# A change to a kernel

A Trainium2 kernel in raw Bass. Each change is traced through the code before it is run; then its result is given, and at the end why.

## The inputs

From the reference program:

~~~python
D_MODEL = 1024
BATCH = 1
SEQ = 256
DEPTH = 2
N_MIXERS = 2
N_META = 16
RMS_EPS = 1e-6
RET_HEADS = 4
RET_QK_DIM = D_MODEL // RET_HEADS
RET_V_DIM = 2 * D_MODEL // RET_HEADS
RET_CHUNK = 128
ROPE_BASE = 10000.0
LRU_WIDTH = D_MODEL
LRU_BLOCKS = 4
LRU_BLOCK_W = LRU_WIDTH // LRU_BLOCKS
LRU_C = 8.0
LRU_CONV_W = 4
LRU_CONV_LEFT = 2
FFN_HIDDEN = 3 * D_MODEL
FFN_CONV_W = 3
FFN_CONV_LEFT = 1
N_RET = (DEPTH + 1) // 2
N_LRU = DEPTH // 2
kernel_name = "hybrid_retention_rglru_convffn_encoder"
_drawn_inputs = setup_inputs
def setup_inputs(seed: int = 0) -> dict:
    key = jax.random.key(seed)
    ks = jax.random.split(key, 20)
    D, R, F, NB, bw = D_MODEL, LRU_WIDTH, FFN_HIDDEN, LRU_BLOCKS, LRU_BLOCK_W
    nrm = jax.random.normal
    a0 = jax.random.uniform(ks[12], (N_LRU, 2, R), jnp.float32, 0.9, 0.999)
    p = a0 ** (1.0 / LRU_C)
    lam = jnp.log(p) - jnp.log1p(-p)
    return {
        "x": nrm(ks[0], (BATCH, SEQ, D), jnp.float32),
        "meta_tokens": nrm(ks[1], (N_META, D), jnp.float32),
        "norm_gains": 1.0 + 0.05 * nrm(ks[2], (DEPTH, 4, D), jnp.float32),
        "ret_w_in": nrm(ks[3], (N_RET, D, 6 * D), jnp.float32) * D ** -0.5,
        "ret_w_out": nrm(ks[4], (N_RET, 2 * D, D), jnp.float32) * (2 * D) ** -0.5,
        "lru_w_in": nrm(ks[5], (N_LRU, D, 2 * R), jnp.float32) * D ** -0.5,
        "lru_conv_w": nrm(ks[6], (N_LRU, LRU_CONV_W, R), jnp.float32) * LRU_CONV_W ** -0.5,
        "lru_conv_b": 0.01 * nrm(ks[7], (N_LRU, R), jnp.float32),
        "lru_w_a": nrm(ks[8], (N_LRU, 2, NB, bw, bw), jnp.float32) * bw ** -0.5,
        "lru_b_a": 0.01 * nrm(ks[9], (N_LRU, 2, R), jnp.float32),
        "lru_w_i": nrm(ks[10], (N_LRU, 2, NB, bw, bw), jnp.float32) * bw ** -0.5,
        "lru_b_i": 0.01 * nrm(ks[11], (N_LRU, 2, R), jnp.float32),
        "lru_lambda": lam,
        "lru_w_out": nrm(ks[13], (N_LRU, R, D), jnp.float32) * R ** -0.5,
        "ffn_w_in": nrm(ks[14], (DEPTH, D, 2 * F), jnp.float32) * D ** -0.5,
        "ffn_conv_w": nrm(ks[15], (DEPTH, FFN_CONV_W, 2 * F), jnp.float32) * FFN_CONV_W ** -0.5,
        "ffn_conv_b": 0.01 * nrm(ks[16], (DEPTH, 2 * F), jnp.float32),
        "ffn_w_out": nrm(ks[17], (DEPTH, F, D), jnp.float32) * F ** -0.5,
    }
def setup_inputs(seed=0):
    import zlib
    import numpy as np
    out = dict(_drawn_inputs(seed))
    spreads = {}
    factors = {'lru_b_a': 45.412, 'lru_b_i': 27.139, 'ffn_conv_b': 3.056}
    for name, (base, spread) in spreads.items():
        noise = np.random.default_rng([zlib.crc32(name.encode()), seed]).standard_normal(out[name].shape)
        drawn = base * np.exp(spread * noise) if base else spread * noise
        out[name] = __import__('jax').numpy.asarray(drawn.astype(out[name].dtype))
    for name, factor in factors.items():
        out[name] = (out[name] * factor).astype(out[name].dtype)
    return out
~~~

## The kernel

This version passes the check below. Parts that the changes do not touch are left out, as marked.

~~~python
from contextlib import ExitStack
import concourse.bass as bass
from concourse import mybir
import numpy as np
F32 = mybir.dt.float32
F16 = mybir.dt.float16
ALU = mybir.AluOpType
ACTF = mybir.ActivationFunctionType
AX_X = mybir.AxisListType.X
P = 128
BANK = 512
EPS = 1e-6
W_SCALE = 2.0 ** 6
A_SCALE = 2.0 ** 4
UNSCALE = 1.0 / (W_SCALE * A_SCALE)
D = 1024
# ... lines 17 to 19 left out
DT = D // P
HEADS = 4
FFN = 3 * D
FT = FFN // P
# ... lines 24 to 29 left out
KC = 8
CW = 512
SUB = 4
RET_IN = [3 * h for h in range(HEADS)]
RET_OUT = 3 * HEADS
FFN_CHUNKS = 2 * FFN // CW
FFN_OUT_K = FFN // (KC * P)
FFN0_IN = RET_OUT + 4
FFN0_OUT = FFN0_IN + FFN_CHUNKS
FFN0_OUT_AT = [FFN0_OUT, FFN0_OUT + 1, FFN0_OUT + 2, FFN0_OUT + 5, FFN0_OUT + 7, FFN0_OUT + 9]
GW0, GW1, XR0, XR1 = FFN0_OUT + 3, FFN0_OUT + 4, FFN0_OUT + 6, FFN0_OUT + 8
GT1, GT0, LRU_OUT = range(FFN0_OUT + 10, FFN0_OUT + 13)
FFN1_IN = LRU_OUT + 2
FFN1_OUT = FFN1_IN + FFN_CHUNKS
CHUNKS = FFN1_OUT + 2 * FFN_OUT_K
PE_ORDER = (list(range(FFN0_OUT)) + FFN0_OUT_AT + [XR0, XR1, GT0, GT1, LRU_OUT, LRU_OUT + 1]
            + list(range(FFN1_IN, CHUNKS)))
RANK = {c: n for n, c in enumerate(PE_ORDER)}
RING = [c for c in PE_ORDER if c not in (FFN0_IN + 1, XR0, XR1, GT0, LRU_OUT + 1, FFN1_IN + 1)]
RING_RANK = {c: n for n, c in enumerate(RING)}
def ffn_out(layer, n):
    return FFN1_OUT + n if layer else FFN0_OUT_AT[n]
def used(c, q=SUB - 1):
    return SUB * RANK[c] + q + 1
# ... lines 54 to 60 left out
def freed(c, q):
    return used(before(c), SUB - 1 if before(c) in STAGGERED else q)
# ... lines 63 to 67 left out
Y_FFN = [HEADS, HEADS + FFN_CHUNKS + 4]
Y_LRU = HEADS + FFN_CHUNKS
# ... lines 70 to 74 left out
def ffn_first(layer):
    return 0 if layer == 0 else T0_LRU_OUT
def build(nc, tokens, gain_cols, gains, lru_pars, ffn_pars, ret_w_in, ret_w_out, lru_w_in, lru_w_a, lru_w_i, lru_w_out,
          ffn_w_in, ffn_w_out, ident, rope, decay, out):
    ctx = ExitStack()
    with ctx:
        def sb(name, shape, dt=F32):
            return ctx.enter_context(nc.sbuf_tensor(name, shape, dt))
        def sem(name):
            return ctx.enter_context(nc.semaphore(name))
        stage = [sb(f"stage{s}", [P, KC, CW]) for s in range(2)]
# ... lines 86 to 109 left out
        cpar = sb("cpar", [P, 2, FFN_CHUNKS, 16])
# ... lines 111 to 171 left out
        elsewhere = {GW0: (gw_hi[0], gw_lo[0]), GW1: (gw_hi[1], gw_lo[1]), XR0: (tail16, work16[:, 0:KC * CW]),
                     FFN0_IN + 1: third, XR1: third, FFN1_IN + 1: third,
                     GT0: (y_hi_flat[:, 0:KC * CW], y_lo_flat[:, 0:KC * CW]), LRU_OUT + 1: (gw_hi[1], gw_lo[1])}
# ... lines 175 to 200 left out
        def tap_col(layer, j, tap, n):
            return cpar[:, layer, j, tap * 4 + n:tap * 4 + n + 1]
# ... lines 203 to 211 left out
        w_landed = [[sem(f"w_landed{s}_{j}") for j in range(2)] for s in range(2)]
        whi_made = sem("whi_made")
        wlo_made = sem("wlo_made")
        w_used = sem("w_used")
# ... lines 216 to 220 left out
        lam_exp = sem("lam_exp")
        eps_set = sem("eps_set")
        warm_set = sem("warm_set")
        ident_landed = sem("ident_landed")
        m_sq = sem("m_sq")
        m_scaled = sem("m_scaled")
        m_sq_b = sem("m_sq_b")
# ... lines 228 to 233 stand in the diff
        sum_m = sem("sum_m")
        ms_up = sem("ms_up")
        rs_est = sem("rs_est")
        rs_made = sem("rs_made")
        ahi_made = sem("ahi_made")
        alo_made = sem("alo_made")
        rope_scaled = sem("rope_scaled")
# ... lines 241 to 298 left out
        def landed(c):
            gates = sum(g <= c and g % 2 == c % 2 for g in (GW0, GW1))
            return 32 * (c // 2 + 1) + 32 * gates
        def flat(w, c, q):
            return w[c % 2][:, 2 * q:2 * q + 2, :].rearrange("p a b -> p (a b)")
        def part(low, c, q):
            if c in elsewhere:
                return elsewhere[c][low][:, 2 * CW * q:2 * CW * (q + 1)]
            return (w_hi, w_lo)[low][RING_RANK[c] % 2][:, 2 * q:2 * q + 2, :].rearrange("p a b -> p (a b)")
        def weights(c):
# ... lines 309 to 314 stand in the diff
            def load(c, pieces, i=0, halves=(0, 1)):
# ... lines 316 to 322 stand in the diff
            def rows(w, k0, half):
                k = k0 + half * KC // 2
                return w.rearrange("(k p) n -> p k n", p=P)[:, k:k + KC // 2, :]
            def half_slot(c, half):
                return stage[c % 2][:, half * KC // 2:(half + 1) * KC // 2, :]
            def load_plain(c, w, k0, n0):
                load(c, lambda half: [(half_slot(c, half), rows(w, k0, half)[:, :, n0:n0 + CW])])
            def load_pair(c, w, n0, n1, i=0, halves=(0, 1)):
                def columns(half, n):
                    return rows(w, 0, half)[:, :, n:n + CW // 2] if isinstance(i, int) and i == 0 else \
                        rows(w, 0, half)[:, :, bass.ds(i * CW + n, CW // 2)]
                load(c, lambda half: [(half_slot(c, half)[:, :, 0:CW // 2], columns(half, n0)),
                                      (half_slot(c, half)[:, :, CW // 2:CW], columns(half, n1))], i, halves)
# ... lines 336 to 344 left out
            def first_rows(k0, n):
                return [(stage[0][:, k0:k0 + n, side * 2 * P:(side + 1) * 2 * P],
                         wi.rearrange("(k p) n -> p k n", p=P)[:, k0:k0 + n, side * D:side * D + 2 * P]) for side in range(2)]
            def load_tokens(n):
                dt, count = TOKEN_LOADS[n]
                sp.dma_start(hT[:, dt:dt + count, :], tokens[:, dt:dt + count, :]).then_inc(x_landed[n], 16)
            for k0, count, signal in ((0, 1, first_landed[0]), (1, 1, first_landed[1]), (2, 2, w_landed[0][0]),
                                      (4, 2, first_landed[2]), (6, 2, w_landed[0][1])):
                if k0 >= 2:
                    load_tokens(k0 // 2 + 1)
                for dst, src in first_rows(k0, count):
                    sp.dma_start(dst, src).then_inc(signal, 16)
            for h in range(HEADS):
                if h:
                    load_pair(RET_IN[h], wi, h * 2 * P, D + h * 2 * P)
                load_plain(RET_IN[h] + 1, wi, 0, 2 * D + h * HEAD_V)
                if h == 0:
                    sp.dma_start(rope_sb[:], rope).then_inc(table_landed, 16)
                    sp.dma_start(ident_sb[:], ident).then_inc(ident_landed, 16)
                    sp.dma_start(par[:], lru_pars).then_inc(par_landed, 16)
                    sp.dma_start(cpar[:], ffn_pars).then_inc(par_landed, 16)
                    sp.dma_start(decay_sb, decay).then_inc(table_landed, 16)
                load_plain(RET_IN[h] + 2, wi, 0, 4 * D + h * HEAD_V)
# ... lines 368 to 374 stand in the diff
                    load_plain(ffn_out(layer, n), ffn_w_out[layer], (n % FFN_OUT_K) * KC,
                               n // FFN_OUT_K * CW)
                    if (layer, n) == (0, FFN_OUT_K - 1):
                        load_gates(GW0, 0)
                        load_gates(GW1, 2)
                    elif (layer, n) == (0, FFN_OUT_K):
                        load_plain(XR0, lru_w_in[0], 0, D)
                    elif (layer, n) == (0, FFN_OUT_K + 1):
# ... lines 383 to 386 left out
            for n in range(2):
                def pieces(half):
                    k = 4 * n + 2 * half
                    rows_k = lru_w_out[0].rearrange("(k p) n -> p k n", p=P)[:, k:k + 2, :]
                    to = half_slot(LRU_OUT + n, half)
                    return [(to[:, 2 * m:2 * m + 2, :], rows_k[:, :, m * CW:(m + 1) * CW]) for m in range(2)]
                load(LRU_OUT + n, pieces)
            load_ffn(1, FFN1_IN)
            sp.wait_ge(h_new, 3 * DT)
            sp.dma_start(g_row, gains[1, 3, :].partition_broadcast(P)).then_inc(g_row_landed, 16)
            sp.wait_ge(blocks_made, 2)
            for f in range(4):
                for r in range(4):
                    for tt in range(2):
                        to = h_rows[r * 32:(r + 1) * 32, tt, :].rearrange("p (d g j) -> p d g j", g=4, j=32)
                        t0 = tt * P + r * 32
                        sp.dma_start(to[:, :, f, :], h_blocks[f * 32:(f + 1) * 32, :, t0:t0 + 32]).then_inc(rows_landed, 16)
            for b in range(4):
                sp.wait_ge(fin_out, b + 1)
                tt, half = b // 2, b % 2
                sp.dma_start(out[0, tt * P:(tt + 1) * P, half * BANK:(half + 1) * BANK],
                             fin[:, tt, half * BANK:(half + 1) * BANK]).then_inc(stored, 16)
            sp.wait_ge(stored, 64)
        @block.scalar
        def _(act):
            def prep(c, q, i=0):
                if (c, q) == (0, 2):
                    act.wait_ge(first_landed[2], 32)
                else:
                    act.wait_ge(w_landed[c % 2][q // 2], landed(c) + 32 * i)
                if c in (GW0, GW1):
                    act.wait_ge(fylo_made, FFN_CHUNKS)
                elif c == GT0:
                    act.wait_ge(w_used, used(ffn_out(0, 2 * FFN_OUT_K - 2)))
                elif c == XR1:
                    act.wait_ge(w_used, used(FFN0_IN + 1))
                elif c == FFN1_IN + 1:
                    act.wait_ge(w_used, used(XR1))
                elif c == LRU_OUT + 1:
# ... lines 426 to 432 stand in the diff
                    act.wait_ge(rs_made, n - 1)
                act.activation(rs0[:, t0:T], ps[:, bank, t0:T], ACTF.Abs_reciprocal_sqrt,
                               bias=eps_sb[:, 0:1]).then_inc(rs_est, 1)
            def load_estimate_table():
                act.activation(est_warm[:], eps_sb[:], ACTF.Abs_reciprocal_sqrt)
            def high(i, dt, t0):
                act.activation(a_hi[:, dt, t0:T], hT[:, dt, t0:T], ACTF.Copy,
                               scale=gain(2 * i, dt)).then_inc(ahi_made, 1)
# ... lines 441 to 447 left out
            def norm_tokens():
                for dt in range(DT):
                    act.wait_ge(x_landed[TOKEN_LOAD_OF[dt]], 16)
                    high(0, dt, 0)
                    if dt < 2:
                        act.wait_ge(first_landed[dt], 32)
                        act.activation(w_hi[0][:, dt, :], stage[0][:, dt, :], ACTF.Copy,
                                       scale=W_SCALE).then_inc(whi_made if dt else first_high, 1)
# ... lines 456 to 468 left out
            def out_square(c, i, half, n, t0, q=SUB - 1):
                if c == LRU_OUT + 1 and n < 3:
                    act.wait_ge(bank_up, 3 * half + n + 1)
                elif n == 0 or half == 1 or c == LRU_OUT + 1:
                    act.wait_ge(w_used, used(c, n if c in STAGGERED else q))
                bank = FULL[i] if i < 2 else (X, Y)[half]
                act.activation(sq[:, half * 4 + n, t0:T], ps[:, bank + n, t0:T], ACTF.Square,
                               scale=UNSCALE).then_inc(m_sq, 1)
            def out_squares(c, i, half, t0, q=SUB - 1):
                for n in range(4):
                    out_square(c, i, half, n, t0, q)
            def part_square(c, i, part, n):
                if part == 0:
                    act.wait_ge(part_up, 4 * i + n + 1)
                else:
                    act.wait_ge(w_used, used(c, n))
                act.activation(sq[:, 4 + n, PARTS[part]], part_out(i, part, n), ACTF.Square,
                               scale=UNSCALE).then_inc(m_sq_b if part else m_sq, 1)
            def part_scale(i, part, n):
                act.activation(mT[:, 4 + n, PARTS[part]], part_out(i, part, n), ACTF.Copy,
                               scale=gain(2 * i + 1, 4 + n)).then_inc(m_part, 1)
            def part_high(i, part, pair):
                act.wait_ge(h_new, i * DT + 4 * part + pair + 1)
                for dt in (2 * pair, 2 * pair + 1):
                    last = act.activation(a_hi[:, dt, PARTS[part]], hT[:, dt, PARTS[part]], ACTF.Copy,
                                          scale=gain(2 * i + 2, dt))
# ... lines 495 to 533 left out
            for q in range(SUB - 1):
# ... lines 535 to 537 left out
            def head_y(h):
                act.wait_ge(y_raw, h + 1)
                act.activation(y_hi[:, 4 * h:4 * h + 4, :], oT, ACTF.Copy).then_inc(yhi_made, 1)
            for h in range(HEADS):
                c = RET_IN[h]
                def qk_high(x):
                    act.wait_ge(rot_done, 2 * h + x + 1)
                    act.activation(halves(qk_hi, x), halves(rotq, x), ACTF.Copy).then_inc(qkhi_made, 1)
# ... lines 546 to 564 left out
                act.activation(s_hi[:, 0:2, :], sT[:, 0:2, :], ACTF.Copy)
                if h == 0:
                    act.wait_ge(zeroed, 2)
                act.activation(s_hi[R_LO:R_LO + META, 2, :], sT[0:META, 2, :], ACTF.Copy)
                act.activation(s_hi[0:META, 2, :], sT[0:META, 2, :], ACTF.Copy).then_inc(shi_made, 1)
# ... lines 570 to 572 left out
                for n, (_, m) in enumerate(TOK_TILES):
                    act.activation(vs[0:m, n, :], ps[0:m, Y + n, :], ACTF.Copy, scale=-0.5 * UNSCALE * A_SCALE,
# ... lines 575 to 584 left out
                for q in range(1, SUB):
# ... lines 586 to 590 left out
                for n in range(4):
                    act.activation(oT[:, n, :], ps[:, Y + n, 0:T], ACTF.Copy, scale=1.0 / A_SCALE ** 2)
                for n in range(4):
                    last = act.activation(osq[:, n, :], ps[:, Y + n, 0:T], ACTF.Square,
                                          scale=1.0 / A_SCALE ** 2)
                last.then_inc(o_sq, 1)
                act.wait_ge(g_out, h + 1)
                act.activation(gT, gT, ACTF.Silu, scale=-0.5 * UNSCALE).then_inc(g_silu, 1)
                for q in range(SUB):
                    prep(c + 4, q)
                if h == 0:
# ... lines 602 to 604 left out
                    act.activation(lam[:, 1, :], lam[:, 0, :], ACTF.Exp, scale=-1.0).then_inc(lam_exp, 1)
# ... lines 606 to 608 left out
            for q in range(SUB):
                prep(c + 2, q)
            out_squares(c + 1, 0, 0, 0)
            for n in (3, 4):
                for q in range(SUB):
                    prep(c + n, q)
            join_parts(c + 3, 0, {n: (FFN0_IN + 1, n) for n in range(SUB)})
# ... lines 616 to 618 left out
            def ffn_chunk(layer, first_in, j):
                t0 = ffn_first(layer)
                b, c = j % 2, first_in + j
                n0 = layer * FFN_CHUNKS + j
# ... lines 623 to 625 left out
                for n in range(4):
                    last = act.activation(u_cv[b][:, n, t0:T], u_in[b][:, n, t0:T], ACTF.Identity,
                                          scale=tap_col(layer, j, 1, n), bias=tap_col(layer, j, 3, n))
                last.then_inc(mid_tap, 1)
                for n in range(4):
                    last = act.activation(u_left[:, n, t0:T - 1], u_in[b][:, n, t0:T - 1], ACTF.Copy,
                                          scale=tap_col(layer, j, 0, n))
# ... lines 633 to 642 left out
                act.activation(y_hi[:, 2 * j:2 * j + 2, t0:T], u_y[b][:, :, t0:T], ACTF.Copy).then_inc(yhi_made, 1)
                prep(c + 3, 1)
            def ffn_in(layer, first_in):
                for j in range(FFN_CHUNKS):
                    ffn_chunk(layer, first_in, j)
            ffn_in(0, FFN0_IN)
            for c in range(FFN0_OUT + 2, GT1 + 1):
                if c == ffn_out(0, 2 * FFN_OUT_K - 2):
                    out_squares(ffn_out(0, FFN_OUT_K - 1), 1, 0, 0)
                for q in range(SUB):
                    if (c, q) not in ((FFN0_OUT + 2, 0), (FFN0_OUT + 2, 1)):
                        prep(c, q)
# ... lines 655 to 662 stand in the diff
                for n in tiles:
                    j = 4 * k + n
                    act.activation(xc[:, j, :], x_raw[k][:, n, :], ACTF.Identity, scale=lpar(LC, LRU_LEFT * DT + j),
                                   bias=lpar(LB, j)).then_inc(x_mid, 1)
            def x_high(k, pair):
                act.wait_ge(x_conv, 2 * k + pair + 1)
                act.activation(xc_hi[k][:, 2 * pair:2 * pair + 2, :], xc[:, 4 * k + 2 * pair:4 * k + 2 * pair + 2, :],
                               ACTF.Copy).then_inc(xhi_made, 1)
            def gates(n):
                blk, d, s = n // 2, n % 2, GATE_SET[n]
                act.wait_ge(gates_up, n + 1)
                for to, base, first in ((lr, LBA, s), (li, LBI, s + 2)):
                    for m in range(2):
                        last = act.activation(to[blk][:, d, m, :], ps[:, first + m, 0:T], ACTF.Tanh,
                                              scale=UNSCALE / 2, bias=lpar(base, d * DT + 2 * blk + m))
# ... lines 678 to 680 left out
            def block_exps(blk):
# ... lines 682 to 684 left out
                for d, m, j in pairs_of(blk):
                    last = act.activation(la[blk][:, d, m, :], lr[blk][:, d, m, :], ACTF.Exp,
                                          scale=spc[:, 1, j:j + 1], bias=spc[:, 1, j:j + 1])
                last.then_inc(exps, 1)
            def block_tanhs(blk):
                act.wait_ge(exps, blk + 1)
                for d, m, j in pairs_of(blk):
                    last = act.activation(lr[blk][:, d, m, :], lr[blk][:, d, m, :], ACTF.Tanh,
                                          scale=spc[:, 0, j:j + 1], bias=spc[:, 0, j:j + 1])
# ... lines 694 to 697 left out
            def block_decay(blk):
                act.wait_ge(q_made, blk + 1)
                act.wait_ge(scanned, 2)
                act.activation(a_late[blk], la[blk], ACTF.Copy, scale=-1.0, bias=1.0).then_inc(a_made, 1)
            def gate_gelu(k):
                act.wait_ge(gt_out, k + 1)
                act.activation(ggel[k][:, :, T0_LRU_OUT:T], ggel[k][:, :, T0_LRU_OUT:T], ACTF.Gelu_apprx_tanh,
                               scale=-0.5 * UNSCALE).then_inc(gt_gelu, 1)
            def lru_y(blk):
                act.wait_ge(ly_raw, blk + 1)
                act.activation(y_hi[:, 2 * blk:2 * blk + 2, T0_LRU_OUT:T],
# ... lines 709 to 717 stand in the diff
            x_middle(1, (2, 3))
            gates(1)
            gates(2)
            block_exps(0)
            x_high(1, 0)
            x_high(1, 1)
            block_tanhs(0)
# ... lines 725 to 743 left out
            prep(LRU_OUT + 1, 0)
            gate_gelu(1)
            prep(LRU_OUT + 1, 1)
            lru_y(2)
            block_decay(3)
            prep(LRU_OUT + 1, 2)
            prep(LRU_OUT + 1, 3)
            for q in range(SUB - 1):
                prep(LRU_OUT + 2, q)
            lru_y(3)
            load_estimate_table()
            prep(LRU_OUT + 2, 3)
            def out_scaled(half, n):
                act.activation(mT[:, half * 4 + n, T0_LRU_OUT:T], ps[:, (X, Y)[half] + n, T0_LRU_OUT:T], ACTF.Copy,
                               scale=gain(5, half * 4 + n)).then_inc(m_part, 1)
            out_squares(LRU_OUT + 1, 2, 0, T0_LRU_OUT, 2)
            out_scaled(0, 0)
            out_scaled(0, 1)
            out_square(LRU_OUT + 1, 2, 1, 0, T0_LRU_OUT)
            out_scaled(0, 2)
            out_square(LRU_OUT + 1, 2, 1, 1, T0_LRU_OUT)
            out_scaled(0, 3)
            out_square(LRU_OUT + 1, 2, 1, 2, T0_LRU_OUT)
            out_square(LRU_OUT + 1, 2, 1, 3, T0_LRU_OUT)
# ... lines 768 to 777 left out
            def fin_square(bank, cols, total, n_before):
                if n_before:
                    act.wait_ge(fin_sum, n_before)
                act.activation(fin_sq[:, cols], ps[:, bank, cols], ACTF.Square, scale=UNSCALE,
                               accum_out=total).then_inc(fin_sum, 1)
            def fin_estimate(tt, total, base, n_sum, n_base):
                act.wait_ge(fin_sum, n_sum)
                act.wait_ge(fin_base, n_base)
                act.activation(fin_s[:, 3, tt:tt + 1], total, ACTF.Abs_reciprocal_sqrt, scale=1.0 / D,
                               bias=base).then_inc(fin_est, 1)
            ffn_in(1, FFN1_IN)
            for n in range(2 * FFN_OUT_K):
                c = FFN1_OUT + n
                if c + 2 < CHUNKS:
                    for q in range(SUB):
# ... lines 793 to 796 left out
                if n == FFN_OUT_K:
                    for tt in range(2):
                        act.wait_ge(w_used, used(FFN1_OUT + FFN_OUT_K - 1))
                        fin_square(X + tt, slice(0, BANK), fin_s[:, 0, tt:tt + 1], tt)
            act.wait_ge(w_used, used(CHUNKS - 1, 0))
            fin_square(Y, slice(0, BANK), fin_s[:, 1, 0:1], 2)
            fin_estimate(0, fin_s[:, 1, 0:1], fin_s[:, 6, 0:1], 3, 1)
            act.wait_ge(w_used, used(CHUNKS - 1, 1))
            fin_square(Y + 1, slice(0, BANK // 2), fin_s[:, 1, 1:2], 3)
            act.wait_ge(w_used, used(CHUNKS - 1))
# ... lines 807 to 809 left out
        def _(dve):
# ... lines 811 to 815 left out
            def after(n):
                dve.wait_ge(dve_step, n)
            def link(ins):
                after(mark(ins))
            def prep(c, q, i=0):
                dve.wait_ge(whi_made, SUB * c + q + 1 + 2 * SUB * i)
                if c in (GW0, GW1):
                    dve.wait_ge(fylo_made, FFN_CHUNKS)
# ... lines 824 to 830 stand in the diff
                link(dve.scalar_tensor_tensor(out=rs1[:, t0:T], in0=ps[:, bank, t0:T], scalar=EPS,
                                              in1=rs1[:, t0:T], op0=ALU.add, op1=ALU.mult))
                dve.scalar_tensor_tensor(out=to[:, t0:T], in0=rs1[:, t0:T], scalar=3.0, in1=rs0[:, t0:T],
                                         op0=ALU.subtract, op1=ALU.mult).then_inc(rs_made, 1)
                dve.wait_ge(rs_made, n)
            def rsqrt_input(i, t0):
                rsqrt(rs_in, STAT_IN[i], t0, ESTIMATE[("pre", i)])
            def norm_low(i, n, dt, t0):
                dve.wait_ge(ahi_made, NORM_BASE[i] + n + 1)
                dve.scalar_tensor_tensor(out=a_lo[:, dt, t0:T], in0=hT[:, dt, t0:T], scalar=gain(2 * i, dt),
                                         in1=a_hi[:, dt, t0:T], op0=ALU.mult,
                                         op1=ALU.subtract).then_inc(alo_made, 1)
# ... lines 843 to 848 left out
            def rsqrt_part(i, part):
                cols = PARTS[part]
                dve.wait_ge(rs_est, ESTIMATE[("post", i, part)])
                link(dve.tensor_tensor(rs1[:, cols], rs0[:, cols], rs0[:, cols], ALU.mult))
                link(dve.scalar_tensor_tensor(out=rs1[:, cols], in0=part_mean(i, part, cols), scalar=EPS,
                                              in1=rs1[:, cols], op0=ALU.add, op1=ALU.mult))
                dve.scalar_tensor_tensor(out=rs[:, cols], in0=rs1[:, cols], scalar=3.0, in1=rs0[:, cols],
                                         op0=ALU.subtract, op1=ALU.mult).then_inc(rs_made, 1)
                dve.wait_ge(rs_made, ESTIMATE[("post", i, part)])
            def part_low(i, part, pair):
                dve.wait_ge(ahi_made, (i + 1) * DT + DT * (i + part) + 2 * pair + 2)
                for dt in (2 * pair, 2 * pair + 1):
                    last = dve.scalar_tensor_tensor(out=a_lo[:, dt, PARTS[part]], in0=hT[:, dt, PARTS[part]],
                                                    scalar=gain(2 * i + 2, dt), in1=a_hi[:, dt, PARTS[part]],
                                                    op0=ALU.mult, op1=ALU.subtract)
                last.then_inc(alo_made, 2)
            def residual_part(i, part):
                cols = PARTS[part]
                dve.wait_ge(m_scaled, i + 1)
                for pair in range(4):
# ... lines 869 to 871 left out
                    link(dve.tensor_tensor(mT[:, two, cols], mT[:, two, cols],
# ... lines 873 to 884 left out
            def residual_parts(i):
# ... lines 886 to 898 left out
                else:
                    link(dve.tensor_tensor(four, four, sq[:, 6:8, :], ALU.add))
                    link(dve.tensor_tensor(two, two, four, ALU.add))
                    dve.tensor_tensor(sq_sum[:], sq[:, 0, :], sq[:, 1, :], ALU.add).then_inc(sum_h, 1)
            def residual(i, t0):
                rsqrt(rs, STAT, t0, ESTIMATE[("post", i)])
                for g in range(len(GROUPS) + 1):
                    if g < len(GROUPS):
# ... lines 907 to 909 left out
                        link(dve.tensor_tensor(mT[:, some, t0:T], mT[:, some, t0:T],
# ... lines 911 to 924 left out
                link(dve.tensor_tensor(six, six, sq[:, 6:8, t0:T], ALU.add))
                link(dve.tensor_tensor(two, two, six, ALU.add))
# ... lines 927 to 934 left out
            for dt in range(DT):
                norm_low(0, dt, dt, 0)
                if dt < 2:
                    dve.wait_ge(whi_made if dt else first_high, 1)
                    dve.scalar_tensor_tensor(out=w_lo[0][:, dt, :], in0=stage[0][:, dt, :], scalar=W_SCALE,
                                             in1=w_hi[0][:, dt, :], op0=ALU.mult,
                                             op1=ALU.subtract).then_inc(wlo_made if dt else first_low, 1)
# ... lines 942 to 955 left out
            link(dve.tensor_tensor(rope_sb[:], rope_sb[:], rs_in[:].unsqueeze(1).to_broadcast([P, 2, T]),
# ... lines 957 to 960 left out
            def head_y(h):
                dve.wait_ge(g_silu, h + 1)
                link(dve.scalar_tensor_tensor(out=oT, in0=oT, scalar=-A_SCALE / 2, in1=gT, op0=ALU.mult,
# ... lines 964 to 966 left out
            def head_low(h):
                dve.wait_ge(yhi_made, h + 1)
                dve.tensor_tensor(y_lo[:, 4 * h:4 * h + 4, :], oT, y_hi[:, 4 * h:4 * h + 4, :],
                                  ALU.subtract).then_inc(ylo_made, 1)
            def parameters():
                dve.wait_ge(par_landed, 32)
                taps = cpar.rearrange("p l c (t g n) -> p (l c) t g n", t=4, g=2)
                for g in range(2):
                    scale = A_SCALE if g == 0 else 1.0
                    last = dve.tensor_scalar(taps[:, :, 0:3, g, :], taps[:, :, 0:3, g, :], scale * -UNSCALE / 2, None,
# ... lines 977 to 979 left out
                link(dve.tensor_scalar(par[:, LC:LC + 32], par[:, LC:LC + 32], -0.5 * UNSCALE * A_SCALE, None,
# ... lines 981 to 984 left out
            def lru_rates():
                dve.wait_ge(lam_exp, 1)
                t_, z, z2, p_ = lam[:, 1, :], lam[:, 2, :], lam[:, 3, :], lam[:, 4, :]
                link(dve.tensor_scalar(z, t_, 2.0, None, ALU.add))
                link(dve.reciprocal(z2, z))
                link(dve.tensor_tensor(z, t_, z2, ALU.mult))
                link(dve.tensor_tensor(z2, z, z, ALU.mult))
                link(dve.tensor_scalar(p_, z2, 1.0 / 19, None, ALU.mult))
                for n in range(17, 1, -2):
                    link(dve.scalar_tensor_tensor(out=p_, in0=p_, scalar=1.0 / n, in1=z2, op0=ALU.add,
                                                  op1=ALU.mult))
                link(dve.scalar_tensor_tensor(out=p_, in0=p_, scalar=1.0, in1=z, op0=ALU.add, op1=ALU.mult))
                link(dve.tensor_scalar(z, par[:, LL:LL + 16], -1.0, 0.0, ALU.mult, ALU.max))
                link(dve.scalar_tensor_tensor(out=z2, in0=p_, scalar=2.0, in1=z, op0=ALU.mult, op1=ALU.add))
# ... lines 999 to 1002 left out
            for h in range(HEADS):
# ... lines 1004 to 1006 left out
                dve.wait_ge(w_used, used(c))
                for x, op in ((0, ALU.subtract), (1, ALU.add)):
                    mark(dve.tensor_tensor(rot[:, x], qk[:, x], cos, ALU.mult))
                    link(dve.tensor_tensor(rotp[:, x], qk[:, 1 - x], sin, ALU.mult))
                    dve.tensor_tensor(rot[:, x], rot[:, x], rotp[:, x], op).then_inc(rot_done, 1)
                def qk_low(x):
                    dve.wait_ge(qkhi_made, 2 * h + x + 1)
                    dve.tensor_tensor(halves(qk_lo, x), halves(rotq, x), halves(qk_hi, x),
                                      ALU.subtract).then_inc(qklo_made, 1)
                def v_evict():
                    dve.wait_ge(w_used, used(c + 1))
# ... lines 1018 to 1033 left out
                else:
# ... lines 1035 to 1039 left out
                    for q in range(1, SUB):
# ... lines 1041 to 1044 left out
                dve.tensor_tensor(s_lo[:, 0:2, :], sT[:, 0:2, :], s_hi[:, 0:2, :], ALU.subtract)
                dve.tensor_tensor(s_hi[R_HI:R_HI + META, 2, :], sT[0:META, 2, :], s_hi[0:META, 2, :],
                                  ALU.subtract).then_inc(slo_made, 1)
# ... lines 1048 to 1051 left out
                for n, (_, m) in enumerate(TOK_TILES):
                    dve.wait_ge(vhi_made, NTT * h + n + 1)
                    to = v_lo[0:m, n, :] if n < 2 else v_hi[R_LO:R_LO + m, n, :]
                    last = dve.scalar_tensor_tensor(out=to, in0=vs[0:m, n, :],
                                                    scalar=vsum[0:m, n, 1:2], in1=v_hi[0:m, n, :],
                                                    op0=ALU.add, op1=ALU.subtract)
# ... lines 1058 to 1064 left out
                dve.wait_ge(w_used, used(c + 2))
# ... lines 1066 to 1071 left out
                for q in range(SUB):
# ... lines 1073 to 1079 left out
            for q in range(SUB):
                prep(c + 2, q)
            out_scale(0, 0)
            for n in (3, 4, 5):
                for q in range(SUB):
# ... lines 1085 to 1092 left out
            def ffn_chunk(layer, first_in, j):
                t0 = ffn_first(layer)
                b, c = j % 2, first_in + j
                s = FFN_BANKS[layer][b]
                n0 = layer * FFN_CHUNKS + j
                dve.wait_ge(w_used, used(c))
                times_rs(u_in[b], s, t0).then_inc(u_out, 1)
                if (layer, j) != (0, 0):
# ... lines 1101 to 1103 left out
                for n in range(4):
                    last = dve.scalar_tensor_tensor(
                        out=u_cv[b][:, n, t0:T - 1], in0=u_in[b][:, n, t0 + 1:T], scalar=tap_col(layer, j, 2, n),
# ... lines 1107 to 1117 left out
                dve.wait_ge(yhi_made, Y_FFN[layer] + j + 1)
                dve.tensor_tensor(y_lo[:, 2 * j:2 * j + 2, t0:T], u_y[b][:, :, t0:T], y_hi[:, 2 * j:2 * j + 2, t0:T],
                                  ALU.subtract).then_inc(fylo_made, 1)
            def ffn_in(layer, first_in):
                dve.wait_ge(par_raw, 1)
                for j in range(FFN_CHUNKS):
                    ffn_chunk(layer, first_in, j)
            ffn_in(0, FFN0_IN)
            for c in range(FFN0_OUT + 2, GT0):
                if c == ffn_out(0, 2 * FFN_OUT_K - 2):
                    out_scale(1, 0)
                for q in range(SUB):
                    prep(c, q)
            part_add(1, 1)
            prep(GT0, 0)
            part_add(1, 2)
            prep(GT0, 1)
# ... lines 1135 to 1141 stand in the diff
                times_rs(x_raw[k], (X, Y)[k]).then_inc(x_out, 1)
            def x_tap(k, pair, tap):
                shift = tap - LRU_LEFT
                a, b = max(0, -shift), T - max(0, shift)
                for n in (2 * pair, 2 * pair + 1):
                    j = 4 * k + n
                    dve.wait_ge(x_mid, j + 1)
# ... lines 1149 to 1159 left out
            def x_low(k, pair):
                dve.wait_ge(xhi_made, 2 * k + pair + 1)
                dve.tensor_tensor(xc_lo[k][:, 2 * pair:2 * pair + 2, :], xc[:, 4 * k + 2 * pair:4 * k + 2 * pair + 2, :],
                                  xc_hi[k][:, 2 * pair:2 * pair + 2, :], ALU.subtract).then_inc(xlo_made, 1)
# ... lines 1164 to 1172 left out
            def lru_v(blk, gated):
                dve.wait_ge(q_made, blk + 1)
                after(gated)
                return mark(dve.scalar_tensor_tensor(out=li[blk], in0=la[blk], scalar=2.0, in1=li[blk],
                                                     op0=ALU.subtract, op1=ALU.mult))
# ... lines 1178 to 1200 left out
            def gate_evict(k):
                dve.wait_ge(w_used, used((GT0, GT1)[k]))
# ... lines 1203 to 1206 left out
                after(both)
                dve.wait_ge(gt_gelu, blk // 2 + 1)
                dve.scalar_tensor_tensor(out=xc[:, two, T0_LRU_OUT:T], in0=hf[:, two, T0_LRU_OUT:T], scalar=-0.5,
                                         in1=gg, op0=ALU.mult, op1=ALU.mult).then_inc(ly_raw, 1)
            def lru_y_low(blk):
                two = slice(2 * blk, 2 * blk + 2)
                dve.wait_ge(yhi_made, Y_LRU + blk + 1)
# ... lines 1214 to 1232 stand in the diff
            v[0] = lru_v(0, gated[0])
            a[0] = lru_a(0)
            gated[1] = gated_x(1)
            lru_q(1)
            gate_evict(0)
            v[1] = lru_v(1, gated[1])
            both[0] = lru_scan(0, lru_drive(0, v[0]), a[0])
# ... lines 1240 to 1253 left out
            prep(LRU_OUT + 1, 0)
# ... lines 1255 to 1257 left out
            prep(LRU_OUT + 1, 1)
            both[3] = lru_scan(3, driven)
            lru_y(3, both[3])
            prep(LRU_OUT + 1, 2)
            lru_y_low(3)
            prep(LRU_OUT + 1, 3)
            prep(LRU_OUT + 2, 0)
            prep(LRU_OUT + 2, 1)
# ... lines 1266 to 1268 left out
            prep(LRU_OUT + 2, 2)
            prep(LRU_OUT + 2, 3)
# ... lines 1271 to 1279 left out
            def final(tt, total, base, bank, cols, n_sum):
                ms, r0, t_, r = [fin_s[:, n, tt:tt + 1] for n in (4, 3, 5, 4)]
                dve.wait_ge(fin_sum, n_sum)
                link(dve.tensor_scalar(ms, total, 1.0 / D, base, ALU.mult, ALU.add))
                fin_scale(bank, tt, cols)
                dve.wait_ge(fin_est, tt + 1)
                link(dve.tensor_scalar(t_, ms, r0, r0, ALU.mult, ALU.mult))
                link(dve.scalar_tensor_tensor(out=r, in0=t_, scalar=3.0, in1=r0, op0=ALU.subtract, op1=ALU.mult))
# ... lines 1288 to 1296 left out
            for n in range(2 * FFN_OUT_K):
                c = FFN1_OUT + n
                if c + 2 < CHUNKS:
                    for q in range(SUB):
# ... lines 1301 to 1320 left out
        def _(pool):
            step = [0]
            def link(ins):
                step[0] += 1
                ins.then_inc(pool_step, 1)
                pool.wait_ge(pool_step, step[0])
            def sum_parts(i):
                pool.wait_ge(m_sq, i * DT + 2)
                ins = pool.tensor_tensor(sq_sum[:], sq[:, 0, :], sq[:, 1, :], ALU.add)
                for dt in (2, 3):
                    link(ins)
                    pool.wait_ge(m_sq, i * DT + dt + 1)
                    ins = pool.tensor_tensor(sq_sum[:], sq_sum[:], sq[:, dt, :], ALU.add)
# ... lines 1334 to 1336 left out
                for n in range(3):
                    if n:
                        link(ins)
                    pool.wait_ge(m_sq_b, 4 * i + n + 1)
                    ins = pool.tensor_tensor(sq_sum[:, cols], sq_sum[:, cols], sq[:, 4 + n, cols], ALU.add)
                ins.then_inc(sum_m, 1)
            for n, size in enumerate((D, HEAD_V)):
                pool.memset(ones_sb[:, n, :], 1.0 / size).then_inc(ones_set, 1)
            pool.memset(v_hi[:, 2, :], 0.0).then_inc(zeroed, 1)
            pool.memset(s_hi[:, 2, :], 0.0).then_inc(zeroed, 1)
            for h in range(HEADS):
                pool.wait_ge(o_sq, h + 1)
                link(pool.tensor_tensor(osq[:, 0:2, :], osq[:, 0:2, :], osq[:, 2:4, :], ALU.add))
                pool.tensor_tensor(osq[:, 0, :], osq[:, 0, :], osq[:, 1, :], ALU.add).then_inc(sum_o, 1)
            pool.wait_ge(ms_up, MEAN[("pre", 0)])
# ... lines 1352 to 1357 stand in the diff
                pe.matmul(o, w_h, x_h, start=start, stop=False)
                pe.matmul(o, w_h, x_l, start=False, stop=False)
                return pe.matmul(o, w_l, x_h, start=False, stop=stop)
            def chunk(c, banks, xh, xl, k0, t0, first=True, last=True, need=None, i=0, stat=None, stat_k=KC - 1,
                      bank3=None):
                wh, wl = weights(c)
                for k in range(KC):
                    if k % 2 == 0:
                        pe.wait_ge(wlo_made, SUB * c + k // 2 + 1 + 2 * SUB * i)
# ... lines 1367 to 1377 left out
                    if k % 2 == 1:
                        mm.then_inc(w_used, 1)
            def chunk_bank3_last(c, banks, xh, xl, t0, stat, stat_k, bank3):
# ... lines 1381 to 1385 left out
                for q in range(SUB):
                    pe.wait_ge(whi_made, SUB * c + q + 1)
# ... lines 1388 to 1394 left out
                    pe.wait_ge(wlo_made, SUB * c + q + 1)
# ... lines 1396 to 1400 left out
                for k in range(KC):
                    mm = tile(3, k)
                    if k % 2 == 1:
                        mm.then_inc(w_used, 1)
            def chunk_first():
                wh, wl = weights(0)
                for ks in ((0,), (1,), (2, 3), (4, 5), (6, 7)):
                    high, low, n_w = (first_high, first_low, 1) if ks == (0,) else (whi_made, wlo_made, ks[0] // 2 + 1)
# ... lines 1409 to 1420 left out
                    for k in ks:
# ... lines 1422 to 1424 left out
                        if k % 2 == 1:
                            mm.then_inc(w_used, 1)
            def normed(i):
                return lambda k: pe.wait_ge(alo_made, i * DT + k + 1)
            def chunk_normed(c, i, t0):
                wh, wl = weights(c)
                for k in range(KC):
                    if k % 2 == 0:
                        pe.wait_ge(wlo_made, SUB * c + k // 2 + 1)
# ... lines 1434 to 1442 left out
                    if k % 2 == 1:
                        mm.then_inc(w_used, 1)
            def normed_parts(c, i, k_mean):
                wh, wl = weights(c)
                bank = PART_BANK[i - 1][0]
                for part, cols in enumerate(PARTS):
                    for k in range(KC):
                        if part == 0 and k % 2 == 0:
                            pe.wait_ge(wlo_made, SUB * c + k // 2 + 1)
# ... lines 1452 to 1462 left out
                        if part and k % 2 == 1:
                            mm.then_inc(w_used, 1)
# ... lines 1465 to 1481 left out
            def chunk_parts(c, i, k0, first):
                for part in range(2):
                    if part and first:
                        pe.wait_ge(m_scaled, i + 1)
                    for k in range(KC):
                        if part == 0 and k % 2 == 0:
                            pe.wait_ge(wlo_made, SUB * c + k // 2 + 1)
                        for n in range(4):
                            mm = part_product(i, part, n, c, k, k0, first and k == 0, False)
                        if part and k % 2 == 1:
                            mm.then_inc(w_used, 1)
            def last_parts(c, i, k0):
                pe.wait_ge(wlo_made, SUB * (c + 1))
                for part in range(2):
                    for n in range(4):
# ... lines 1497 to 1500 left out
                        mm.then_inc(w_used if part else part_up, 1)
# ... lines 1502 to 1591 left out
            def ffn_in(layer, first_in, i_sub):
                t0 = ffn_first(layer)
                if layer == 0:
                    normed_parts(first_in, i_sub, 2)
                else:
                    chunk_normed(first_in, i_sub, t0)
                chunk_bank3_last(first_in + 1, FFN_BANKS[layer][1], a_hi, a_lo, t0, mean_input(i_sub, t0), (2, 4)[layer],
                                 stat_in_read(i_sub))
                with pe.Fori(0, FFN_CHUNKS // 2 - 1) as i:
                    for b in range(2):
                        pe.wait_ge(u_out, layer * FFN_CHUNKS + b + 1 + 2 * i)
                        chunk(first_in + 2 + b, FFN_BANKS[layer][b], a_hi, a_lo, 0, t0, i=i)
            def gated(layer):
                return lambda k: pe.wait_ge(fylo_made, layer * FFN_CHUNKS + k // 2 + 1)
            ffn_in(0, FFN0_IN, 1)
            for n in range(2 * FFN_OUT_K - 1):
                half, kg = divmod(n, FFN_OUT_K)
                if kg == 0:
                    pe.wait_ge(u_out, FFN_CHUNKS - 1 + half)
# ... lines 1611 to 1639 left out
            chunk(GT1, Y, a_hi, a_lo, 0, T0_LRU_OUT)
            pe.wait_ge(r_out, 8)
            for blk in range(LRU_BLOCKS):
                c = LRU_OUT + blk // 2
                wh, wl = weights(c)
                pe.wait_ge(yhi_made, Y_LRU + blk + 1)
                for half in range(2):
# ... lines 1647 to 1653 stand in the diff
                                k, o = 2 * blk + kk, ps[:, X + m, T0_LRU_OUT:T]
                                for w in (wh, wl):
                                    pe.matmul(o, w[:, 2 * q + kk, m * P:(m + 1) * P], y_hi[:, k, T0_LRU_OUT:T],
                                              start=k == 0 and w is wh, stop=False)
                        pe.wait_ge(ylo_made, HEADS + blk + 1)
                    for m in range(4):
                        col = slice(m * P, (m + 1) * P)
# ... lines 1661 to 1670 left out
                    mm.then_inc(w_used, 1)
# ... lines 1672 to 1676 left out
            pe.wait_ge(u_out, 2 * FFN_CHUNKS - 1)
# ... lines 1678 to 1689 left out
            for n in range(2 * FFN_OUT_K - 1):
                c, (half, kg) = FFN1_OUT + n, divmod(n, FFN_OUT_K)
                for k in range(KC):
                    if k % 2 == 0:
                        pe.wait_ge(wlo_made, SUB * c + k // 2 + 1)
# ... lines 1695 to 1699 left out
                    if k % 2 == 1:
                        mm.then_inc(w_used, 1)
                if n == 0:
                    pe.wait_ge(u_out, 2 * FFN_CHUNKS)
            wh, wl = weights(CHUNKS - 1)
            pe.wait_ge(wlo_made, SUB * CHUNKS)
            for tt, parts in ((0, ()), (1, (0,)), (1, (1,))):
                for k in range(KC):
                    mm = tokens(tt, 1, (FFN_OUT_K - 1) * KC + k, wh[:, k, :], wl[:, k, :], parts)
                mm.then_inc(w_used, 2 if parts == (1,) else 1)
_PLAIN = ["ret_w_in", "ret_w_out", "lru_w_in", "lru_w_a", "lru_w_i", "lru_w_out", "ffn_w_in", "ffn_w_out"]
def columns(v):
    return v.reshape(-1, P).T
def laid_out(inputs):
# ... lines 1714 to 1717 left out
    ffn_pars = taps.reshape(2, 4, 2, FFN_CHUNKS, 2, P).transpose(5, 0, 3, 1, 2, 4).reshape(P, 2, FFN_CHUNKS, 16)
# ... lines 1719 to 1745 left out
~~~

## The check

Each version is built for the chip and then run in the instruction-level simulator with its race detector on. The run must end, and the outputs must be finite and agree with the reference within bounds. A version can fail by a data race, a semaphore race, a deadlock, NaN or inf, wrong values, a read of memory that it has not written, or a refusal by the build. The simulator fills memory that was never written with NaN and refuses most reads of bytes that still belong to an earlier tile.

## Change 1, to the kernel above

~~~diff
--- before.py
+++ after.py
@@ -228,6 +228,7 @@
         m_part = sem("m_part")
         part_up = sem("part_up")
         part_added = sem("part_added")
+        pool_low = sem("pool_low")
         h_new = sem("h_new")
         h_sq = sem("h_sq")
         sum_h = sem("sum_h")
@@ -309,6 +310,8 @@
             if c in elsewhere:
                 return [v.rearrange("p (k n) -> p k n", n=CW) for v in elsewhere[c]]
             return w_hi[RING_RANK[c] % 2], w_lo[RING_RANK[c] % 2]
+        def counted(c, q):
+            return SUB + 1 if (c, q) == (LRU_OUT + 1, 0) else 1
         block = ctx.enter_context(nc.Block())
         @block.sync
         def _(sp):
@@ -316,7 +319,10 @@
                 s = c % 2
                 for half in halves:
                     if c >= 2:
-                        sp.wait_ge(wlo_made, SUB * (c - 2) + 2 * half + 2 + 2 * SUB * i)
+                        if isinstance(i, int) and c - 2 == LRU_OUT:
+                            sp.wait_ge(pool_low, 2 * half + 2)
+                        else:
+                            sp.wait_ge(wlo_made, SUB * (c - 2) + 2 * half + 2 + 2 * SUB * i)
                     views = pieces(half)
                     for dst, src in views:
                         sp.dma_start(dst, src).then_inc(w_landed[s][half], max(16, 32 // len(views)))
@@ -368,7 +374,10 @@
             for n, (half, kg) in enumerate(RET_OUT_ORDER):
                 load_plain(RET_OUT + n, wo, kg * KC, half * CW)
             def load_ffn(layer, first_in):
-                with sp.Fori(0, FFN_CHUNKS // 2) as i:
+                if layer:
+                    for b in range(2):
+                        load_pair(first_in + b, ffn_w_in[layer], b * 2 * P, FFN + b * 2 * P)
+                with sp.Fori(layer, FFN_CHUNKS // 2) as i:
                     for b in range(2):
                         load_pair(first_in + b, ffn_w_in[layer], b * 2 * P, FFN + b * 2 * P, i)
                 for n in range(2 * FFN_OUT_K):
@@ -426,7 +435,8 @@
                     act.wait_ge(gates_up, 8)
                 elif c >= 2 and c not in elsewhere:
                     act.wait_ge(w_used, freed(c, q) + 2 * SUB * i)
-                act.activation(part(0, c, q), flat(stage, c, q), ACTF.Copy, scale=W_SCALE).then_inc(whi_made, 1)
+                act.activation(part(0, c, q), flat(stage, c, q), ACTF.Copy,
+                               scale=W_SCALE).then_inc(whi_made, counted(c, q))
             def estimate(bank, t0, up, n_up, n):
                 act.wait_ge(up, n_up)
                 if n > 1:
@@ -655,8 +665,6 @@
             join_parts(ffn_out(0, 2 * FFN_OUT_K - 1), 1, {2: (GT0, 0), 3: (GT0, 1)})
             prep(GT0, 2)
             prep(GT0, 3)
-            prep(LRU_OUT, 0)
-            prep(LRU_OUT, 1)
             estimate_input(2, 0)
             def x_middle(k, tiles):
                 act.wait_ge(x_out, k + 1)
@@ -709,9 +717,7 @@
                                xc[:, 2 * blk:2 * blk + 2, T0_LRU_OUT:T], ACTF.Copy).then_inc(yhi_made, 1)
             act.activation(est_warm[:], eps_sb[:], ACTF.Tanh)
             x_middle(0, range(4))
-            prep(LRU_OUT, 2)
             x_high(0, 0)
-            prep(LRU_OUT, 3)
             x_high(0, 1)
             x_middle(1, (0, 1))
             gates(0)
@@ -824,7 +830,7 @@
                 elif c >= 2 and c not in elsewhere:
                     dve.wait_ge(w_used, freed(c, q) + 2 * SUB * i)
                 dve.scalar_tensor_tensor(out=part(1, c, q), in0=flat(stage, c, q), scalar=W_SCALE, in1=part(0, c, q),
-                                         op0=ALU.mult, op1=ALU.subtract).then_inc(wlo_made, 1)
+                                         op0=ALU.mult, op1=ALU.subtract).then_inc(wlo_made, counted(c, q))
             def rsqrt(to, bank, t0, n):
                 dve.wait_ge(rs_est, n)
                 link(dve.tensor_tensor(rs1[:, t0:T], rs0[:, t0:T], rs0[:, t0:T], ALU.mult))
@@ -1135,7 +1141,6 @@
             residual_parts(1)
             prep(GT0, 2)
             prep(GT0, 3)
-            prep(LRU_OUT, 0)
             rsqrt_input(2, 0)
             def x_evict(k):
                 dve.wait_ge(w_used, used((XR0, XR1)[k]))
@@ -1214,19 +1219,16 @@
                 dve.tensor_tensor(y_lo[:, two, T0_LRU_OUT:T], xc[:, two, T0_LRU_OUT:T],
                                   y_hi[:, two, T0_LRU_OUT:T], ALU.subtract).then_inc(ylo_made, 1)
             x_evict(0)
-            prep(LRU_OUT, 1)
             x_taps(0, 0, (0, 1, 3))
             x_taps(0, 1, (0,))
             x_low(0, 0)
             x_taps(0, 1, (1, 3))
             x_evict(1)
             x_low(0, 1)
-            prep(LRU_OUT, 2)
             x_taps(1, 0, (0, 1, 3))
             x_taps(1, 1, (0, 1, 3))
             v, a, both = {}, {}, {}
             gated = {0: gated_x(0)}
-            prep(LRU_OUT, 3)
             x_low(1, 0)
             x_low(1, 1)
             lru_q(0)
@@ -1352,6 +1354,13 @@
             sum_parts(0)
             pool.wait_ge(ms_up, MEAN[("pre", 1)])
             sum_parts(1)
+            for q in range(SUB):
+                pool.wait_ge(w_landed[LRU_OUT % 2][q // 2], landed(LRU_OUT))
+                pool.wait_ge(w_used, freed(LRU_OUT, q))
+                raw = flat(stage, LRU_OUT, q)
+                link(pool.tensor_scalar(raw, raw, W_SCALE, None, ALU.mult))
+                link(pool.tensor_copy(part(0, LRU_OUT, q), raw))
+                pool.tensor_tensor(part(1, LRU_OUT, q), raw, part(0, LRU_OUT, q), ALU.subtract).then_inc(pool_low, 1)
         @block.tensor
         def _(pe):
             def three(o, w_h, w_l, x_h, x_l, start, stop):
@@ -1647,7 +1656,10 @@
                     q = 2 * (blk % 2) + half
                     if (blk, half) == (0, 1):
                         pe.wait_ge(gt_out, 2)
-                    pe.wait_ge(wlo_made, SUB * c + q + 1)
+                    if c == LRU_OUT:
+                        pe.wait_ge(pool_low, q + 1)
+                    else:
+                        pe.wait_ge(wlo_made, SUB * c + q + 1)
                     if half == 0:
                         for m in range(4):
                             for kk in range(2):
~~~

### Trace

1. The hunks in order.
 - Semaphore `pool_low` is new.
 - `counted(c, q)` gives 5 for (LRU_OUT+1, 0) and 1 otherwise.
 - SP `load`: the static load after LRU_OUT waits on `pool_low`.
 - `load_ffn(1)`: the first trip is peeled and the Fori starts at `layer`.
 - ACT and DVE `prep` increment by `counted`.
 - ACT and DVE lose their four `prep(LRU_OUT, q)` each.
 - Pool gains four rounds over stage[0] and the w_hi/w_lo ring.
 - PE waits on `pool_low` for chunk LRU_OUT.

2. Constants. FFN_CHUNKS = 12 and FFN_OUT_K = 3, so FFN0_IN = 16 and FFN0_OUT = 28. FFN0_OUT_AT = [28, 29, 30, 33, 35, 37], GW0 = 31, GW1 = 32, XR0 = 34, XR1 = 36, GT1 = 38, GT0 = 39, LRU_OUT = 40, FFN1_IN = 42, FFN1_OUT = 54, CHUNKS = 60.

3. Are the counts of `whi_made` and `wlo_made` still right? Chunks 0 to 39 bring each to 160. Chunk 40 adds nothing. Chunk 41 at q = 0 adds 5, giving 165, and the DVE wait there is SUB*41+1 = 165. The next values are 166, 167, 168. Chunk 42 q = 0 gives 169 = 4*42+1. The last is 4*60 = 240, which equals `SUB * CHUNKS`. Is a wait for 161 to 164 left? The static load of 42 and PE's chunk 40 both move to `pool_low`. Load 43 waits for 4*41+2 = 166 and 168, which are q = 1 and q = 3 of chunk 41. The counts hold.

4. Does the peeled loop load the same columns and wait correctly? The peeled `load_pair(42, ...)` has i = 0: `columns` takes n:n+256, and `load` waits `pool_low` >= 2 for half 0 and >= 4 for half 1. Load 43 follows in the peeled pair. The Fori from 1 to 6 gives i = 1..5, with `bass.ds(i * CW + n, ...)`. At i = 1, chunk 42, the wait is 160+2+8 = 170, which is q = 1 of chunk 42 after step 3. At i = 5 it is 202, which is q = 1 of chunk 50. i is a loop value there, so `isinstance(i, int)` selects the old wait, as it already selects the slice form in `columns`. Layer 0 has `if layer` false and starts at 0. Six pairs in each layer, unchanged.

5. Pool's landing wait. `landed(40)` = 32*21 + 32 for GW1 (32 is even, 31 is not) = 704 on w_landed[0][q//2]. LRU_OUT's `pieces` gives two views of 16 each per half, so each half contributes 32. Can the load of 42 push the semaphore past 704 too early? It waits for `pool_low` 2 and 4, and those come only after Pool passed the 704 waits of that half. ACT's last earlier wait on this semaphore is landed(38) = 672. It precedes DVE's increments for chunk 38, on which load 40 waits. ACT's next is landed(42) = 736. No increment can meet a wrong wait.

6. Stage bytes. Pool writes `raw` in place: `pool.tensor_scalar(raw, raw, W_SCALE, ...)`. Does anyone else still read stage[0]? Chunk 38's readers finished before load 40 (wlo_made 154 and 156). Chunk 40 has no ACT or DVE reader now. The overwrite by load 42 of half 0 needs pool_low 2, so q = 0 and 1 have subtracted; half 1 needs 4. Closed.

7. Ring bytes. RING runs ..., 35, 37, 38, 40, 42, 44, ..., so chunk 40 shares its slot with 37, and the next writer of that slot is 44. Pool waits `w_used` for `freed(40, q)`, the same threshold ACT and DVE had. PE used 37 only after wlo_made for it, which follows the ACT write and DVE's read of w_hi. RANK[37] = 33, so the count is at most 136. Chunk 44 waits for PE's use of 40, which comes after PE's `pool_low` wait. The definition of `before` is left out, but its argument and use are as before.

8. Order inside Pool. The Trainium skill (GPSIMD Engine Reference) says consecutive Pool instructions are no barrier between the Q7 cores. Here every operation stays in its own partitions, and in addition `link` waits for the scaling before the copy and for the copy before the subtract. The subtract carries `pool_low`. PE's wait therefore covers both the w_hi copy and the w_lo result. Consecutive q touch disjoint 1024-column pieces.

9. Legality and values. All Pool operands are SBUF; the PSUM ban is not touched. Scaling by 2^6 is exact in fp32; the copy rounds to fp16 and the difference is fp16, as `Copy` with scale followed by mult and subtract gave. PE reads `weights(40)`, the same ring tensors as `part`. `flat`, `part`, `landed` and `counted` are all in build scope. An increment of 5 on a compute instruction resembles the existing `then_inc(alo_made, 2)`.

10. Does PE lose an ordering by leaving `wlo_made` for chunk 40? Before block 0 it waits `yhi_made` >= Y_LRU+1. ACT produces that after `ly_raw`, which DVE produces after evictions, gates and scan 0. This is later than every removed DVE prep, so the X banks are no less protected.

11. Do DVE and ACT lose one? Before `x_evict(0)` the whi 161 wait proved that ACT had left `join_parts`; `rsqrt_input(2, 0)` waits `rs_est`, made by ACT's later `estimate_input`. The 162 wait is covered by the same. The 163 wait followed `x_middle(0)`; DVE's taps wait `x_mid` per tile, and tiles 5 and up come after all of set 0. The 164 wait followed `x_high(0, 0)`; `x_low(1, 0)` waits `xhi_made` 3. On ACT, the dropped w_used threshold of at most 136 is reached by `join_parts(..., 1, ...)`, whose squares wait for used(37, n), and by the later mean. Some bodies are left out, but the visible waits replace what was removed.

12. Deadlock? Pool starts chunk 40 after `sum_parts(1)`, which needs squares of chunks up to 37. It then needs load 40, which needs DVE's prep of 38, issued before GT0. Neither needs `pool_low`. PE reaches its `pool_low` wait after GT1 and the gates. SP blocks on load 42 only after loads 40 and 41 are issued, and load 41 waits wlo_made up to 160. ACT's and DVE's prep(42) need load 42 and used(38), both reachable. No cycle appears.

13. Weighing. No fault was met. The riskiest access is Pool's in-place write of stage[0] against the load of chunk 42; it is closed by `sp.wait_ge(pool_low, 2 * half + 2)`. The leap from 160 to 165 is closed by `counted`. What remains open is small: aliases of the ring or semaphore totals in lines left out. The forecast is a pass.

Verdict before the run: it passes the check (chance of passing: 88 in 100).

### Result

The version passed the check. It also gave the right result on a Trainium2 chip.

## Why change 1 passed

A near version failed with a data race:

~~~text
RaceCondition: Single-core race (core 0)
WRITE(stage0) without proper synchronization with prior op READ(stage0) which is DVE instruction #592, but this WRITE is only synchronized with DVE instructions through #590. The current op is SDMA packets on HWDGE queue of SP (qSPDynamicHW) engines 0,1,2,3,4,5,6,7,8,9,10,11,12,13,14,15 (#154 on engine 0).
[cut]
~~~

From that version to this one:

~~~diff
--- before.py
+++ after.py
@@ -320,5 +320,5 @@
                 for half in halves:
                     if c >= 2:
-                        if isinstance(c, int) and c - 2 == LRU_OUT:
+                        if isinstance(i, int) and c - 2 == LRU_OUT:
                             sp.wait_ge(pool_low, 2 * half + 2)
                         else:
@@ -375,5 +375,8 @@
                 load_plain(RET_OUT + n, wo, kg * KC, half * CW)
             def load_ffn(layer, first_in):
-                with sp.Fori(0, FFN_CHUNKS // 2) as i:
+                if layer:
+                    for b in range(2):
+                        load_pair(first_in + b, ffn_w_in[layer], b * 2 * P, FFN + b * 2 * P)
+                with sp.Fori(layer, FFN_CHUNKS // 2) as i:
                     for b in range(2):
                         load_pair(first_in + b, ffn_w_in[layer], b * 2 * P, FFN + b * 2 * P, i)
~~~

Pool now reads and rescales `stage[0]` for chunk 40 (LRU_OUT), so the load of chunk 42 must wait on Pool. Every later even load must wait on DVE, because DVE reads those chunks. One loop body holds a single wait for its b = 0 load, so the first trip is peeled. There `i` is the int 0, and `isinstance(i, int) and c - 2 == LRU_OUT` picks `pool_low`. In `sp.Fori(layer, ...)`, trips 1 to 5 take the `wlo_made` wait: 170 for half 0 of chunk 44, up to 202 for chunk 52.

The near version tested `isinstance(c, int)`, which is true in every trip, and did not peel. All six b = 0 loads waited for `pool_low` 2 and 4, totals that stay met once Pool has finished chunk 40. From trip 1 on, nothing tied the DMA write to DVE's read of the previous even chunk. The message says this: a write of stage0 by SP's DMA against a DVE read, synchronized through #590 but not #592. The earlier sync likely comes from the b = 1 load's wait; the message does not name the chunk.

The rule comes from the code and the message: here SP's DMA may refill a `stage` slot only after a wait that covers its actual last reader. `counted(c, q)` keeps the `wlo_made` thresholds true by adding chunk 40's missing 4.

The trace in hindsight. The forecast was right. Step 4 decided it: it worked out which wait the peeled trip and the loop trips take, and its 170 and 202 recount correctly. Step 3 (160 to 165, ending at 240), step 5 (704 and 672) and step 7 (slot shared by 37, 40 and 44; 136) also hold. The last step ranked Pool's in-place write first; the near version instead broke the wait of the later loop trips, which step 4 had covered. Step 7 rested on the left-out `before`, and step 11 partly on the left-out `join_parts`; the pass settles both for the simulator, and the separate chip run gave the right result.

To carry over. When one chunk's staging work moves to another engine with its own semaphore, check on every trip of a loop that refills the slot that the wait covers the last read of it; a threshold already reached orders nothing later.
